# Retuning the FFN phase: modulation-step pacing, weight-tile rotation, vector-queue ordering hints, and w_ffn2 tiles held across the last group's two token ranges

A Trainium2 kernel in Tile, reviewed for correctness before it was run.

## The reference

~~~python
import math
import jax, jax.numpy as jnp
from jax import lax
import numpy as np
D_MODEL = 1024
BATCH = 1
SEQ = 512
DEPTH = 2
GRID_W = 64
CTX_LEN = 256
HEAD_DIM = 64
BRANCH_WIDTH = D_MODEL // 2
FOURIER_GROUP_DIM = 64
FOURIER_GROUPS = BRANCH_WIDTH // FOURIER_GROUP_DIM
CONV_WIDTH = BRANCH_WIDTH
CONV_KERNEL = 31
GQA_Q_HEADS = BRANCH_WIDTH // HEAD_DIM
GQA_GROUP = 4
GQA_KV_HEADS = GQA_Q_HEADS // GQA_GROUP
DIFF_QK_DIM = HEAD_DIM
DIFF_V_DIM = 2 * HEAD_DIM
DIFF_HEADS = BRANCH_WIDTH // DIFF_V_DIM
N_BRANCH = 4
FFN_HIDDEN = -(-8 * D_MODEL // (3 * 256)) * 256
ROPE_BASE = 10000.0
AXIS_ROT_DIM = HEAD_DIM // 2
Q_BLOCK = 128
EPS = 1e-6
LN_EPS = 1e-5
_IN_SIZES = (BRANCH_WIDTH,
             2 * CONV_WIDTH,
             GQA_Q_HEADS * HEAD_DIM,
             GQA_KV_HEADS * HEAD_DIM,
             GQA_KV_HEADS * HEAD_DIM,
             DIFF_HEADS * 2 * DIFF_QK_DIM,
             DIFF_HEADS * 2 * DIFF_QK_DIM,
             DIFF_HEADS * DIFF_V_DIM,
             N_BRANCH * D_MODEL)
IN_COLS = sum(_IN_SIZES)
SPLIT_IDX = tuple(int(v) for v in np.cumsum(_IN_SIZES)[:-1])
kernel_name = "hybrid_gated_dit_block"
def rms_norm(x, g):
    x32 = x.astype(jnp.float32)
    y = x32 * lax.rsqrt(jnp.mean(x32 * x32, axis=-1, keepdims=True) + EPS)
    return (y * g.astype(jnp.float32)).astype(x.dtype)
def layer_norm(x, g, b):
    x32 = x.astype(jnp.float32)
    mu = jnp.mean(x32, axis=-1, keepdims=True)
    var = jnp.mean(jnp.square(x32 - mu), axis=-1, keepdims=True)
    y = (x32 - mu) * lax.rsqrt(var + LN_EPS)
    return (y * g.astype(jnp.float32) + b.astype(jnp.float32)).astype(x.dtype)
def modulate(h, shift, scale):
    return h * (1.0 + scale) + shift
def axial_rope_tables(n_rows):
    row = jnp.repeat(jnp.arange(n_rows, dtype=jnp.float32), GRID_W)
    col = jnp.tile(jnp.arange(GRID_W, dtype=jnp.float32), n_rows)
    inv = ROPE_BASE ** (-jnp.arange(0, AXIS_ROT_DIM, 2, dtype=jnp.float32) / AXIS_ROT_DIM)
    ang = jnp.concatenate([row[:, None] * inv, col[:, None] * inv], axis=-1)
    return jnp.cos(ang), jnp.sin(ang)
def rope(x, cos, sin):
    half = x.shape[-1] // 2
    x32 = x.astype(jnp.float32)
    x1, x2 = x32[..., :half], x32[..., half:]
    return jnp.concatenate([x1 * cos - x2 * sin, x2 * cos + x1 * sin], axis=-1).astype(x.dtype)
def fourier_mix(z):
    b, l, _ = z.shape
    zg = z.reshape(b, l, FOURIER_GROUPS, FOURIER_GROUP_DIM).astype(jnp.float32)
    f = jnp.fft.fft2(zg, axes=(1, 3), norm="ortho").real
    return f.reshape(b, l, BRANCH_WIDTH).astype(z.dtype)
def conformer_conv(z, w, bias, ln_g, ln_b):
    a, g = jnp.split(z, 2, axis=-1)
    u = a * jax.nn.sigmoid(g)
    pad = CONV_KERNEL // 2
    y = lax.conv_general_dilated(u, w[:, None, :].astype(u.dtype), window_strides=(1,),
                                 padding=[(pad, pad)], dimension_numbers=("NWC", "WIO", "NWC"),
                                 feature_group_count=CONV_WIDTH) + bias
    return jax.nn.silu(layer_norm(y, ln_g, ln_b))
def gqa_q(zq, g, cos, sin):
    b, l, _ = zq.shape
    q = rms_norm(zq.reshape(b, l, GQA_Q_HEADS, HEAD_DIM), g).transpose(0, 2, 1, 3)
    if cos is not None:
        q = rope(q, cos, sin)
    return q.reshape(b, GQA_KV_HEADS, GQA_GROUP, l, HEAD_DIM)
def gqa_kv(zk, zv, g, cos, sin):
    b, l, _ = zk.shape
    k = rms_norm(zk.reshape(b, l, GQA_KV_HEADS, HEAD_DIM), g).transpose(0, 2, 1, 3)
    v = zv.reshape(b, l, GQA_KV_HEADS, HEAD_DIM).transpose(0, 2, 1, 3)
    if cos is not None:
        k = rope(k, cos, sin)
    return k, v
def diff_q(zq, cos, sin):
    b, l, _ = zq.shape
    q = zq.reshape(b, l, DIFF_HEADS, 2, DIFF_QK_DIM).transpose(0, 2, 3, 1, 4)
    if cos is not None:
        q = rope(q, cos, sin)
    return q
def diff_kv(zk, zv, cos, sin):
    b, l, _ = zk.shape
    k = zk.reshape(b, l, DIFF_HEADS, 2, DIFF_QK_DIM).transpose(0, 2, 3, 1, 4)
    v = zv.reshape(b, l, DIFF_HEADS, DIFF_V_DIM).transpose(0, 2, 1, 3)
    if cos is not None:
        k = rope(k, cos, sin)
    return k, v
def gqa_attend(q, k, v):
    s = jnp.einsum("bhgqd,bhkd->bhgqk", q, k).astype(jnp.float32) * (HEAD_DIM ** -0.5)
    p = jax.nn.softmax(s, axis=-1).astype(v.dtype)
    return jnp.einsum("bhgqk,bhkd->bhgqd", p, v)
def diff_attend(q, k, v, lam):
    s = jnp.einsum("bhmqd,bhmkd->bhmqk", q, k).astype(jnp.float32) * (DIFF_QK_DIM ** -0.5)
    p = jax.nn.softmax(s, axis=-1)
    w = (p[:, :, 0] - lam * p[:, :, 1]).astype(v.dtype)
    return jnp.einsum("bhqk,bhkd->bhqd", w, v)
def sweep_query_blocks(fn, q):
    *lead, s, d = q.shape
    nb = s // Q_BLOCK
    qb = jnp.moveaxis(q.reshape(*lead, nb, Q_BLOCK, d), -3, 0)
    out = jnp.moveaxis(lax.map(fn, qb), 0, -3)
    return out.reshape(*out.shape[:-3], s, out.shape[-1])
def gqa_merge(o):
    b, _, _, l, d = o.shape
    return o.reshape(b, GQA_Q_HEADS, l, d).transpose(0, 2, 1, 3).reshape(b, l, GQA_Q_HEADS * d)
def diff_merge(o, g, lam_init):
    b, h, l, dv = o.shape
    o = rms_norm(o, g) * (1.0 - lam_init)
    return o.transpose(0, 2, 1, 3).reshape(b, l, h * dv)
def context_keys_values(pc, lp):
    k, v = gqa_kv(pc[3], pc[4], lp["k_norm"], None, None)
    kd, vd = diff_kv(pc[6], pc[7], None, None)
    return (k, v, kd, vd)
def mixer_stream(parts, lp, cos, sin, ctx_kv, lam, lam_init):
    zf, zconv, zgq, zgk, zgv, zdq, zdk, zdv, zgate = parts
    y_four = fourier_mix(zf) @ lp["w_four"]
    y_conv = conformer_conv(zconv, lp["conv_w"], lp["conv_b"], lp["conv_ln_g"], lp["conv_ln_b"]) @ lp["w_conv"]
    q = gqa_q(zgq, lp["q_norm"], cos, sin)
    k, v = gqa_kv(zgk, zgv, lp["k_norm"], cos, sin)
    qd = diff_q(zdq, cos, sin)
    kd, vd = diff_kv(zdk, zdv, cos, sin)
    if ctx_kv is None:
        o_gqa = gqa_attend(q, k, v)
        o_diff = diff_attend(qd, kd, vd, lam)
    else:
        kc, vc, kdc, vdc = ctx_kv
        k_all = jnp.concatenate([k, kc], axis=2)
        v_all = jnp.concatenate([v, vc], axis=2)
        kd_all = jnp.concatenate([kd, kdc], axis=3)
        vd_all = jnp.concatenate([vd, vdc], axis=2)
        o_gqa = sweep_query_blocks(lambda qb: gqa_attend(qb, k_all, v_all), q)
        o_diff = sweep_query_blocks(lambda qb: diff_attend(qb, kd_all, vd_all, lam), qd)
    y_gqa = gqa_merge(o_gqa) @ lp["w_gqa"]
    y_diff = diff_merge(o_diff, lp["diff_norm"], lam_init) @ lp["w_diff"]
    b, l, _ = zgate.shape
    gates = jax.nn.sigmoid(zgate.reshape(b, l, N_BRANCH, D_MODEL))
    ys = jnp.stack([y_four, y_conv, y_gqa, y_diff], axis=2)
    return jnp.sum(gates * ys, axis=2) @ lp["w_out"]
def swiglu(h, w1, w3, w2):
    return (jax.nn.silu(h @ w1) * (h @ w3)) @ w2
def setup_inputs(seed: int = 0) -> dict:
    key = jax.random.key(seed)
    ks = iter(jax.random.split(key, 40))
    def nrm(shape, scale):
        return scale * jax.random.normal(next(ks), shape, jnp.float32)
    def gain(shape):
        return 1.0 + nrm(shape, 0.02)
    L = DEPTH
    return {
        "x": nrm((BATCH, SEQ, D_MODEL), 1.0),
        "c": nrm((BATCH, D_MODEL), 1.0),
        "ctx": nrm((BATCH, CTX_LEN, D_MODEL), 1.0),
        "c_ctx": nrm((D_MODEL,), 1.0),
        "w_ada": nrm((L, D_MODEL, 6 * D_MODEL), 0.5 * D_MODEL ** -0.5),
        "b_ada": nrm((L, 6 * D_MODEL), 0.02),
        "norm_mix": gain((L, D_MODEL)),
        "w_in": nrm((L, D_MODEL, IN_COLS), D_MODEL ** -0.5),
        "w_four": nrm((L, BRANCH_WIDTH, D_MODEL), BRANCH_WIDTH ** -0.5),
        "conv_w": nrm((L, CONV_KERNEL, CONV_WIDTH), CONV_KERNEL ** -0.5),
        "conv_b": nrm((L, CONV_WIDTH), 0.02),
        "conv_ln_g": gain((L, CONV_WIDTH)),
        "conv_ln_b": nrm((L, CONV_WIDTH), 0.02),
        "w_conv": nrm((L, CONV_WIDTH, D_MODEL), CONV_WIDTH ** -0.5),
        "q_norm": gain((L, HEAD_DIM)),
        "k_norm": gain((L, HEAD_DIM)),
        "w_gqa": nrm((L, GQA_Q_HEADS * HEAD_DIM, D_MODEL), (GQA_Q_HEADS * HEAD_DIM) ** -0.5),
        "lam_q1": nrm((L, DIFF_QK_DIM), 0.1),
        "lam_k1": nrm((L, DIFF_QK_DIM), 0.1),
        "lam_q2": nrm((L, DIFF_QK_DIM), 0.1),
        "lam_k2": nrm((L, DIFF_QK_DIM), 0.1),
        "diff_norm": gain((L, DIFF_V_DIM)),
        "w_diff": nrm((L, DIFF_HEADS * DIFF_V_DIM, D_MODEL), (DIFF_HEADS * DIFF_V_DIM) ** -0.5),
        "w_out": nrm((L, D_MODEL, D_MODEL), D_MODEL ** -0.5),
        "norm_ffn": gain((L, D_MODEL)),
        "w_ffn1": nrm((L, D_MODEL, FFN_HIDDEN), D_MODEL ** -0.5),
        "w_ffn3": nrm((L, D_MODEL, FFN_HIDDEN), D_MODEL ** -0.5),
        "w_ffn2": nrm((L, FFN_HIDDEN, D_MODEL), FFN_HIDDEN ** -0.5),
        "final_norm": gain((D_MODEL,)),
    }
def reference(x, c, ctx, c_ctx, w_ada, b_ada, norm_mix, w_in, w_four, conv_w, conv_b, conv_ln_g,
              conv_ln_b, w_conv, q_norm, k_norm, w_gqa, lam_q1, lam_k1, lam_q2, lam_k2, diff_norm,
              w_diff, w_out, norm_ffn, w_ffn1, w_ffn3, w_ffn2, final_norm):
    n_rows = x.shape[1] // GRID_W
    cos, sin = axial_rope_tables(n_rows)
    silu_c = jax.nn.silu(c)
    silu_cc = jax.nn.silu(c_ctx)
    for l in range(DEPTH):
        last = l == DEPTH - 1
        lam_init = 0.8 - 0.6 * math.exp(-0.3 * l)
        lp = dict(w_four=w_four[l], conv_w=conv_w[l], conv_b=conv_b[l], conv_ln_g=conv_ln_g[l],
                  conv_ln_b=conv_ln_b[l], w_conv=w_conv[l], q_norm=q_norm[l], k_norm=k_norm[l],
                  w_gqa=w_gqa[l], diff_norm=diff_norm[l], w_diff=w_diff[l], w_out=w_out[l])
        mod_x = (silu_c @ w_ada[l] + b_ada[l])[:, None, :]
        sh_m, sc_m, g_m, sh_f, sc_f, g_f = jnp.split(mod_x, 6, axis=-1)
        mod_c = silu_cc @ w_ada[l] + b_ada[l]
        csh_m, csc_m, cg_m, csh_f, csc_f, cg_f = jnp.split(mod_c, 6, axis=-1)
        lam = (jnp.exp(jnp.sum(lam_q1[l].astype(jnp.float32) * lam_k1[l].astype(jnp.float32)))
               - jnp.exp(jnp.sum(lam_q2[l].astype(jnp.float32) * lam_k2[l].astype(jnp.float32)))
               + lam_init)
        hx = modulate(rms_norm(x, norm_mix[l]), sh_m, sc_m)
        hc = modulate(rms_norm(ctx, norm_mix[l]), csh_m, csc_m)
        px = jnp.split(hx @ w_in[l], SPLIT_IDX, axis=-1)
        pc = jnp.split(hc @ w_in[l], SPLIT_IDX, axis=-1)
        ctx_kv = context_keys_values(pc, lp)
        x = x + g_m * mixer_stream(px, lp, cos, sin, ctx_kv, lam, lam_init)
        if not last:
            ctx = ctx + cg_m * mixer_stream(pc, lp, None, None, None, lam, lam_init)
            ctx = ctx + cg_f * swiglu(modulate(rms_norm(ctx, norm_ffn[l]), csh_f, csc_f),
                                      w_ffn1[l], w_ffn3[l], w_ffn2[l])
        x = x + g_f * swiglu(modulate(rms_norm(x, norm_ffn[l]), sh_f, sc_f),
                             w_ffn1[l], w_ffn3[l], w_ffn2[l])
    return rms_norm(x, final_norm)
_drawn_inputs = setup_inputs
def setup_inputs(seed=0):
    import zlib
    import numpy as np
    out = dict(_drawn_inputs(seed))
    spreads = {}
    factors = {'norm_mix': 8.0,
     'conv_b': 8.0,
     'conv_ln_g': 8.0,
     'conv_ln_b': 8.0,
     'q_norm': 8.0,
     'k_norm': 8.0,
     'lam_q1': 8.0,
     'lam_k1': 8.0,
     'lam_q2': 3.773,
     'lam_k2': 8.0,
     'diff_norm': 8.0,
     'norm_ffn': 6.673,
     'final_norm': 2.734}
    for name, (base, spread) in spreads.items():
        noise = np.random.default_rng([zlib.crc32(name.encode()), seed]).standard_normal(out[name].shape)
        drawn = base * np.exp(spread * noise) if base else spread * noise
        out[name] = __import__('jax').numpy.asarray(drawn.astype(out[name].dtype))
    for name, factor in factors.items():
        out[name] = (out[name] * factor).astype(out[name].dtype)
    return out
~~~

## The kernel before

This version passed the check below.

Parts that the change does not touch are left out, as marked.

~~~python
import math
from contextlib import ExitStack
import numpy as np
import concourse.bass as bass
import concourse.tile as tile
from concourse import mybir
from concourse.masks import make_identity
from concourse._compat import with_exitstack
F32 = mybir.dt.float32
F32R = mybir.dt.float32r
AF = mybir.ActivationFunctionType
ALU = mybir.AluOpType
AX = mybir.AxisListType
PSUM = bass.MemoryType.PSUM
DRAM = bass.MemoryType.DRAM
P = 128
D = 1024
NC_ = D // P
X = 512
CT = 256
NTOK = X + CT
DEPTH = 2
FF = 2816
NF = FF // P
KT = 31
EPS = 1e-6
LN_EPS = 1e-5
UB = X + KT - 1 + CT + KT - 1
AB = UB - (KT - 1)
CO = X + KT - 1
GF_ = ((0.4, 0.2, 0.2, 0.1, 0.1), (0.3, 0.25, 0.25, 0.1, 0.1))
GK = (0.5, 2.5)
NTP = (5, 7)
FT = ((0, 2), (2, 1))
GAP = 1.5
NTD = (1, 2)
DF_ = ((0.4, 0.25, 0.2, 0.15), (0.55, 0.15, 0.3, 0.0))
NTS = (2, 2)
AJ = 2
NAF = 3
NAN = 4
NAQ = 0
NSL = 4
WB = (0, 3)
PRE = (0.9, 0.9, 0.6, 0.5, 0.5)
OFF_F, OFF_C, OFF_GQ, OFF_GK, OFF_GV, OFF_DQ, OFF_DK, OFF_DV, OFF_G = (
    0, 512, 1536, 2048, 2176, 2304, 2816, 3328, 3840)
def segs(lo, hi):
    out = []
    if lo < X:
        out.append((lo, min(hi, X), 0))
    if hi > X:
        out.append((max(lo, X), hi, 1))
    return out
@with_exitstack
def block_kernel(ctx: ExitStack, tc: tile.TileContext, x, c, ctx_in, c_ctx, w_ada, b_ada, norm_mix, w_in,
                 w_four, conv_w, conv_b, conv_ln_g, conv_ln_b, w_conv, q_norm, k_norm, w_gqa, lam_q1, lam_k1,
                 lam_q2, lam_k2, diff_norm, w_diff, w_out, norm_ffn, w_ffn1, w_ffn3, w_ffn2, final_norm,
                 t_cos, t_sin, t_dft, t_dftc, t_c64, t_s64, out):
    nc = tc.nc
    cp = ctx.enter_context(tc.tile_pool(name="cp", bufs=1))
    hp = ctx.enter_context(tc.tile_pool(name="hp", bufs=1))
    accp = ctx.enter_context(tc.tile_pool(name="accp", bufs=8))
    wp = ctx.enter_context(tc.tile_pool(name="wp", bufs=4))
    tp = ctx.enter_context(tc.tile_pool(name="tp", bufs=3))
    smp = ctx.enter_context(tc.tile_pool(name="smp", bufs=3))
    dp = ctx.enter_context(tc.tile_pool(name="dp", bufs=1, space=DRAM))
    def ttile(n=512, name="t"):
        t = tp.tile([P, 512], F32, tag="t", name=name)
        return t[:, :n]
    ident = cp.tile([P, P], F32, name="ident")
    make_identity(nc, ident)
    ones2 = cp.tile([P, 2], F32, name="ones2")
    nc.vector.memset(ones2, 1.0)
    half2 = cp.tile([P, 2], F32, name="half2")
# ... lines 76 to 78 left out
    mean1 = cp.tile([P, 1], F32, name="mean1")
    nc.vector.memset(mean1, 1.0 / 512)
    mhalf = cp.tile([P, 16], F32, name="mhalf")
    nc.vector.memset(mhalf, -0.5)
    cosT = cp.tile([P, X], F32, name="cosT")
    sinT = cp.tile([P, X], F32, name="sinT")
    cols = cp.tile([P, 4, P], F32, name="cols")
    sil = cp.tile([P, NC_, 32], F32, name="sil")
    neglam = cp.tile([P, DEPTH], F32, name="neglam")
    xd = dp.tile([NC_, P, NTOK], F32, name="xd")
    C_BADA, C_NM, C_NF = 0, 96, 112
    mods = {}
    def col(g, i):
        return cols[:, g, i:i + 1]
    psx = ctx.enter_context(ExitStack())
    lastp = [None]
    lastn = [None]
    AD = {mybir.EngineType.Activation, mybir.EngineType.DVE}
    def ada_steps(l, b, pt, bufs, live=(2, 2, 2)):
# ... lines 98 to 100 left out
        def load(i):
            q, k = chunks[i]
            c0 = b * 2048 + q * 512
            nc.sync.dma_start(raws[i % len(raws)], w_ada[l, k * P:(k + 1) * P, c0:c0 + 512])
        for i in range(len(raws)):
            load(i)
        yield
        for i, (q, k) in enumerate(chunks):
            w = raws[i % len(raws)]
            for r in range(nr):
                s = sil[:, k, r:r + 1]
                with tc.issue_after(lastn[0]):
                    if k:
                        nc.vector.scalar_tensor_tensor(accs[r], w, s, accs[r], op0=ALU.mult, op1=ALU.add)
                    else:
                        nc.vector.tensor_scalar(accs[r], w, s, None, op0=ALU.mult)
            if i + len(raws) < len(chunks):
                load(i + len(raws))
            if k == NC_ - 1:
                for r in range(nr):
                    if q == 0 and r == 0:
                        tbs = pt()
                        if b == 0:
                            mods[l] = cp.tile([P, 48, 2], F32, tag=f"mod{l}", name=f"mod{l}")
                        m = mods[l]
                    tb_ = tbs[(q * nr + r) % len(tbs)]
                    for j in range(4):
                        nc.tensor.transpose(tb_[:, j * P:(j + 1) * P], accs[r][:, j * P:(j + 1) * P], ident)
# ... lines 129 to 133 left out
        for r in range(nr):
            lastp[0] = nc.vector.tensor_add(m[:, b * 16:(b + 1) * 16, r], m[:, b * 16:(b + 1) * 16, r],
                                 cols[:, 0, C_BADA + 48 * l + 16 * b:C_BADA + 48 * l + 16 * (b + 1)]).ins
        def fold(o, cn):
            for r in range(nr):
                nc.vector.tensor_scalar(m[:, o:o + 8, r], m[:, o:o + 8, r], 1.0, None, op0=ALU.add)
                nc.vector.tensor_mul(m[:, o:o + 8, r], m[:, o:o + 8, r], cols[:, 0, cn + 8 * l:cn + 8 * l + 8])
        if b == 0:
# ... lines 142 to 147 left out
    def rstd(stat, n, scale, eps, name="r"):
        v = smp.tile([P, 16], F32, tag="var", name="var")
        nc.vector.tensor_scalar(v[:, :n], stat, scale, eps, op0=ALU.mult, op1=ALU.add)
        r = smp.tile([P, 16], F32, tag="rst", name=name) if name == "r" else smp.tile([P, 12], F32, tag=name, name=name, bufs=2)
        nc.gpsimd.tensor_tensor(r[:, :n], v[:, :n], mhalf[:, :n], op=ALU.pow)
        return r
    def affine(h, k, lo, hi, v, mod, oA, oB, on_act):
        for a, b, rr in segs(lo, hi):
            sc, sh = mod[:, oA + k, rr:rr + 1], mod[:, oB + k, rr:rr + 1]
# ... lines 157 to 162 left out
        lastn[0] = nc.vector.tensor_sub(h[:, 1, k, lo:hi], v, h[:, 0, k, lo:hi]).ins
    def norm_range(bank, xs, h, mod, oA, oB, lo, hi):
        nt = (hi - lo) // P
        acc = ttile(hi - lo, "nacc")
# ... lines 167 to 194 left out
    wpool = [lambda tag, dt, n: wp.tile([P, 4, P], dt, tag=tag, name=tag, bufs=n)]
    def wsplit(st, n):
# ... lines 197 to 200 left out
        return [(wh[:, i], wl[:, i]) for i in range(n)]
    def wload(W, r0, c0, nk):
        res = []
        for kb in range(0, nk, 4):
# ... lines 205 to 209 left out
    def wstage(W, r0, c0):
        s = wp.tile([P, 4, P], F32, tag="ws", name="ws", bufs=3)
        nc.sync.dma_start(s, W[r0:r0 + 4 * P, c0:c0 + P].rearrange("(c p) n -> p c n", p=P))
        return s
    def wchunk(W, r0, c0):
        return wsplit(wstage(W, r0, c0), 4)
    PREC = (OFF_C + 512, OFF_C, OFF_C + 512 + P)
    lastv = [None]
    xT = []
    h = hp.tile([P, 2, NC_, NTOK], F32R, tag="h", name="h")
    first = ExitStack()
    pp = first.enter_context(tc.tile_pool(name="pp", bufs=1, space=PSUM, reuse_waits="tile"))
    def fbank():
        return pp.tile([P, 512], F32, tag="f", name="pf", bufs=2)
    def bank():
        return pp.tile([P, 512], F32, tag="T", name="pT", bufs=2)
    def sbank():
        return pp.tile([P, 2, NTOK], F32, tag="S", name="pS", bufs=1)
    with ExitStack() as st:
        ip = st.enter_context(tc.tile_pool(name="ip", bufs=1, reuse_waits="tile"))
        turn = [0]
        def tb(name):
            turn[0] += 1
            return bank() if turn[0] % 2 else fbank()
        rows = [ip.tile([P, P], F32, name=f"rows{g}") for g in range(4)]
        rc = ip.tile([P, P], F32, name="rc")
        xrow = ip.tile([P, 6, D], F32, name="xrow")
# ... lines 237 to 249 left out
        ccol = smp.tile([P, 16], F32, tag="ccol", name="ccol", bufs=1)
        nc.vector.tensor_copy(ccol, pc[:, :16])
        nc.vector.memset(sil, 0.0)
        th = smp.tile([P, 16], F32, tag="sil", name="th", bufs=1)
# ... lines 254 to 258 left out
        def ada_load(hf):
            ws = []
            for k in range(NC_):
                w = ip.tile([P, 2, 512], F32, tag="wada", name="wada", bufs=10)
                nc.sync.dma_start(w, w8[k * P:(k + 1) * P, 0, :, hf])
                ws.append(w)
            return ws
        def ada_mm(pa, ws, i):
            for k in (2 * i, 2 * i + 1):
                for j in range(2):
# ... lines 269 to 271 left out
        mods[0] = cp.tile([P, 48, 2], F32, tag="mod0", name="mod0")
        sel = ip.tile([P, 2, 2], F32, name="sel")
        bada = ip.tile([P, 2, NC_], F32, name="bada")
# ... lines 275 to 298 left out
        ssum = smp.tile([P, 6], F32, tag="ssum", name="ssum", bufs=1)
        ssq = smp.tile([P, 6, 4], F32, tag="ssq", name="ssq", bufs=1)
        for i in range(NC_):
            xT.append(accp.tile([P, NTOK], F32, tag="acc", name="xn"))
        raws = ip.tile([P, NC_, NTOK], F32, name="raws")
# ... lines 304 to 321 left out
        def whi(s):
            wh = wp.tile([P, 4, P], F32R, tag="wh", name="wh")
            nc.scalar.copy(wh, s)
            return wh
        def wlo(s, wh):
            wl = wp.tile([P, 4, P], F32R, tag="wl", name="wl")
# ... lines 328 to 331 left out
        pres = {}
        def part(k, lo, hi, ws):
            for i, w in enumerate(ws):
                wh, wl = w[k % 4]
# ... lines 336 to 344 left out
        with tc.manual_schedule(engines={mybir.EngineType.PE} | AD):
# ... lines 346 to 366 left out
            pa = pp.tile([P, 512], F32, tag="pv", name="pa", bufs=1)
# ... lines 368 to 405 left out
            pa = pp.tile([P, 512], F32, tag="pv", name="pa", bufs=1)
# ... lines 407 to 453 left out
        lamv = ip.tile([P, 4, DEPTH, 64], F32, name="lamv")
# ... lines 455 to 457 left out
        lq = ip.tile([P, 2, DEPTH, 64], F32, name="lq")
        ls = ip.tile([P, 2, DEPTH], F32, name="ls")
# ... lines 460 to 464 left out
        for l in range(DEPTH):
            li = 0.8 - 0.6 * math.exp(-0.3 * l)
            nc.vector.tensor_scalar(neglam[:, l:l + 1], neglam[:, l:l + 1], -li, None, op0=ALU.add)
    def mm3(o, ws, xh, xl):
        n = len(ws)
        for k in range(n):
# ... lines 471 to 492 left out
    class Stream:
        raw = held = freed = 0
        def dma(self, u):
            W, r0, c0 = u.needs[len(u.raw)]
            t = wp.tile([P, 4, P], F32, tag="ws", name="ws", bufs=3)
# ... lines 498 to 500 left out
        def hi(self, u):
            wh = wp.tile([P, 4, P], F32R, tag="wh", name="wh")
# ... lines 503 to 505 left out
        def lo(self, u):
            i = len(u.wt)
            wl = wp.tile([P, 4, P], F32R, tag="wl", name="wl")
# ... lines 509 to 537 left out
    def mm3u(o, u, i0, nk, xh, xl, rel):
        cols_ = o.shape[-1]
        for k in range(nk):
            wh, wl = u.tile(i0 + k // 4)[k % 4]
# ... lines 542 to 551 left out
    for l in range(DEPTH):
        last = l == DEPTH - 1
        NT = X if last else NTOK
# ... lines 555 to 558 left out
        GF, DF = GF_[l], DF_[l]
        mod = mods[l]
        cw = 1 + l
        with ExitStack() if l else first as st:
            sp = st.enter_context(tc.tile_pool(name="sp", bufs=8, reuse_waits="tile"))
            if l:
                pp = st.enter_context(tc.tile_pool(name="pp", bufs=1, space=PSUM, reuse_waits="tile"))
            def stile(shape, dt=F32, name="s"):
# ... lines 567 to 569 left out
                t = sp.tile([P, 2 * NTOK], dt, tag="s", name=name)
# ... lines 571 to 576 left out
            def etile(n=NTOK, name="e"):
                t = sp.tile([P, NTOK], F32, tag="e", name=name, bufs=3)
                return t[:, :n]
            r52 = [(0, X)] if last else [(0, X), (X, NTOK)]
            NU = X + KT - 1 if last else UB
            NA = X if last else AB
            def utile(n, name):
                return sp.tile([P, NU], F32, tag="u", name=name, bufs=5)[:, :n]
            def pttile():
                t = sp.tile([P, 2, 6, 2 * P], F32R, tag="pt", name="pt", bufs=1)
# ... lines 587 to 595 left out
            def gt_tile(n):
                t = sp.tile([P, halves[0][1]], F32, tag="g", name="tg", bufs=2)
                return t[:, :n]
            def unit(ws, lo, hi):
                o = fbank()
                mm3(o[:, :hi - lo], ws, *hh(lo, hi))
# ... lines 602 to 606 left out
            NTAP = NTP[l]
# ... lines 608 to 626 left out
            if l:
                pres = {}
            def one(i, ws, lo, hi):
                return pres[i, lo] if (i, lo) in pres else unit(ws, lo, hi)
            for cch in range(4):
# ... lines 632 to 652 left out
            NR = 384 if not last else 256
            zs = stile([4, NR], name="zs")
            zd = stile([4, NR], name="zd")
            zm = smp.tile([P, 4, 2], F32, tag="zm", name="zm", bufs=1)
# ... lines 657 to 682 left out
            def gate_units(b, yh):
                def body(u, n):
                    for lo, hi in halves:
                        rel = hi == NT
                        if b == 0 and lo == 0:
                            macc.append(accp.tile([P, NTOK], F32, tag="acc", name="macc"))
# ... lines 689 to 743 left out
            def qk_gqa(u, hs, gcol, isq, res):
                n = hs[-1][1]
                e = sp.tile([P, NT], F32, tag="qe", name="qe", bufs=1) if isq else etile(name="ke")
# ... lines 747 to 798 left out
            def scores(q, k, ks, t, ko, nk):
                S = sbank()
# ... lines 801 to 811 left out
            def row_max(S, nk, scale):
                nm = smp.tile([P, 2], F32, tag="nm", name="nm")
# ... lines 814 to 819 left out
            def exps(S, nk, scale, nm):
                ss = smp.tile([P, 2], F32, tag="ss", name="ss")
# ... lines 822 to 898 left out
            def ytile(name):
                return sp.tile([P, NT], F32, tag="y", name=name, bufs=4 if last else 2)
            def park(ys, name):
                if last:
                    return
                for i in range(2):
                    if i < len(ys) and not isinstance(ys[i], tuple):
                        d = dp.tile([P, NTOK], F32, name=f"{name}{i}")
# ... lines 907 to 945 left out
            ust = sp.tile([P, 2, 3, X], F32, tag="pt", name="us", bufs=1)
# ... lines 947 to 986 left out
            class Filler:
# ... lines 988 to 1041 left out
                def flush(self):
                    self.rest()
                    self.catch_up(object)
            def cost(nmm, rr):
                return sum(nmm * (hi - lo) / 2400.0 for lo, hi in rr)
            steps = [(j, t) for j in range(4) for t in range(nqt)]
# ... lines 1048 to 1061 left out
            def proj_dq(hd, box):
                def body(u):
                    e = sp.tile([P, NT], F32, tag="qe", name="qe", bufs=1)
# ... lines 1065 to 1109 left out
            def park1(ys, i, name):
                if last:
                    return
                d = dp.tile([P, NTOK], F32, name=f"{name}{i}")
# ... lines 1114 to 1116 left out
            ENG = {mybir.EngineType.PE, mybir.EngineType.DVE, mybir.EngineType.Activation}
            with tc.manual_schedule(engines=ENG):
# ... lines 1119 to 1138 left out
                def issue(i):
                    j, t = steps[i]
                    ko, nk = krange(t)
                    S = scores(qbox[j], qbox["k"], (j // 2, j // 2), t, ko, nk)
                    rq = qs[j][1]
                    return row_max(S, nk, rq[:, 2 * t:2 * t + 2])
                def sums(ss):
                    nc.vector.reciprocal(ss, ss)
                    sb = smp.tile([P, 2, 64], F32, tag="sb", name="sb", bufs=2)
# ... lines 1148 to 1156 left out
                for i, (j, t) in enumerate(steps):
# ... lines 1158 to 1195 left out
                    pvs = pp.tile([P, 512], F32, tag="pv", name="pv", bufs=1)
# ... lines 1197 to 1228 left out
                def issue(i):
                    t = steps[i][1]
                    ko, nk = krange(t)
                    S = scores(box["q"], box["k"], (0, 1), t, ko, nk)
                    return row_max(S, nk, 0.125)
                def combine(es, ss, rss):
                    rs = smp.tile([P, 2], F32, tag="rs", name="rs", bufs=5)
                    nc.vector.reciprocal(rs, ss)
                    nc.vector.scalar_tensor_tensor(ss[:, 1:2], rs[:, 1:2], neglam[:, l:l + 1], ss[:, 0:1],
                                                   op0=ALU.mult, op1=ALU.mult)
                    nc.vector.scalar_tensor_tensor(es[0], es[1], ss[:, 1:2], es[0], op0=ALU.mult, op1=ALU.add)
                    rss.append(rs)
                    return es[0]
# ... lines 1242 to 1250 left out
                for i, (hd, t) in enumerate(steps):
                    p = i % nqt
                    if cln is None and not tapq:
                        cln = conv_ln()
                        fill.park(cln, 0.0)
                    if hd == 3 and p == nqt - 1:
                        drain(cln)
                        conv_split(0, 3)
                    if p == 0:
                        o = ytile("yd")
                        yd.append(o)
                        v = box["v"]
                    ko, nk = krange(t)
                    k0, nkt_ = ko // P, nk // P
                    end = p == nqt - 1
                    if not end:
                        nm_ = issue(i + 1)
                        fill.run(wt(t) * DF[0])
# ... lines 1269 to 1273 left out
                    transp(w_, pt5, p % 2, nkt_)
                    if not end:
                        es = exps(*nm_)
                        fill.run(wt(t) * DF[1])
# ... lines 1278 to 1282 left out
                    if p % 2 == 0:
                        pvs = pp.tile([P, 512], F32, tag="pv", name="pv", bufs=1)
                    if p % 2 == 1:
                        for i_, (vi, pi) in enumerate(((0, 0), (1, 0), (0, 1))):
                            for kt in range(nkt_):
                                nc.tensor.matmul(pvs[:, :256], lhsT=v[:, vi, k0 + kt], rhs=pt[:, pi, kt],
                                                 start=(kt == 0 and i_ == 0), stop=(kt == nkt_ - 1 and i_ == 2))
                        clk[0] += nkt_ * 0.32
                        lo = (t - 1) * P
                        for u_ in range(2):
                            nc.tensor.transpose(pvs[:, 256 + u_ * P:256 + (u_ + 1) * P],
                                                rss[p - 1 + u_][:, 0:1].to_broadcast([P, P]), ident)
                    if not end:
                        fill.run(wt(t) * DF[2])
                    if p % 2 == 1:
                        nc.scalar.copy(o[:, lo:lo + 256], pvs[:, :256])
                        nc.vector.tensor_mul(o[:, lo:lo + 256], o[:, lo:lo + 256], pvs[:, 256:])
                    if not end:
                        w_ = combine(*es, rss)
                        run_taps(NTD[l], True)
# ... lines 1303 to 1320 left out
            conv_split(3, 4)
            ada = []
            if True:
                ab = []
                def three():
                    flat = sbank().rearrange("p a b -> p (a b)")
                    return [flat[:, i * 512:(i + 1) * 512] for i in range(3)]
                def abufs():
                    if not ab:
                        ab.extend(utile(512, "wada") for _ in range(5))
                    return ab[:2], ab[2:]
                ada = [ada_steps(l, b, three, abufs, (1, 1, 1) if last else (2, 2, 2)) for b in (1, 2)]
            def dense(units, skip=0):
                for i, u in enumerate(units):
                    for j, c_ in enumerate(u.g):
                        stream.feed([u] + units[i + 1:i + 3])
                        if i >= skip and ada and j % AJ == AJ - 1:
                            try:
                                next(ada[0])
                            except StopIteration:
                                ada.pop(0)
            cu = gate_units(1, yc)
            dense(cu[:2], 2)
# ... lines 1344 to 1347 left out
            dense(gate_units(3, ydh))
            for a in ada:
                drain(a)
        with ExitStack() as st:
            gp = st.enter_context(tc.tile_pool(name="gp", bufs=1, reuse_waits="tile"))
            pf = st.enter_context(tc.tile_pool(name="pf", bufs=1, space=PSUM, reuse_waits="tile"))
            def gbank():
                return pf.tile([P, 512], F32, tag="f", name="pf", bufs=5)
            def tbank():
                return pf.tile([P, 512], F32, tag="T", name="pT", bufs=2)
            fast = not last
            if fast:
                for i in range(3):
                    tbl = gp.tile([P, 2, 4, 384], F32R, tag="tb", name="tb", bufs=3)
                gp.tile([P, 512], F32, tag="wada", name="wada", bufs=4)
                gp.tile([P, 4, P], F32, tag="sq", name="sq", bufs=5)
                gp.tile([P, NTOK], F32, tag="ts", name="ts", bufs=2)
                gp.tile([P, 2, NT], F32R, tag="ga", name="g", bufs=6)
            else:
                gp.tile([P, 512], F32, tag="tf", name="tf", bufs=2)
                gp.tile([P, 512], F32, tag="wada", name="wada", bufs=4)
                gp.tile([P, 2, NT], F32R, tag="ga", name="g", bufs=6)
            if last:
                deep = {"ws": 8, "wh": 3, "wl": 3}
                for tag, n in deep.items():
                    gp.tile([P, 4, P], F32 if tag == "ws" else F32R, tag=tag, name=tag, bufs=n)
                def both(tag, dt, n):
                    wcount[tag] = wcount.get(tag, 0) + 1
                    if tag == "ws" or wcount[tag] % 7 < 3:
                        return gp.tile([P, 4, P], dt, tag=tag, name=tag, bufs=deep[tag])
                    return wp.tile([P, 4, P], dt, tag=tag, name=tag, bufs=4)
                wcount = {}
                wpool[0] = both
            gcount = [6]
            def gtile(name):
                if fast:
                    return gp.tile([P, 2, NT], F32R, tag="ga", name=name, bufs=6)
                i = gcount[0] % 14
                gcount[0] += 1
                return gp.tile([P, 2, NT], F32R, tag="ga" if i < 6 else "gm", name=name, bufs=6 if i < 6 else 8)
            if fast:
                tbl = gp.tile([P, 2, 4, 384], F32R, tag="tb", name="tb", bufs=3)
# ... lines 1390 to 1392 left out
            else:
                mg = [gtile("mg") for n in range(NC_)]
            xT = []
            for lo, hi in oh:
                for n in range(NC_):
                    nc.scalar.copy(mg[n][:, 0, lo:hi], macc[n][:, lo:hi])
                    nc.vector.tensor_sub(mg[n][:, 1, lo:hi], macc[n][:, lo:hi], mg[n][:, 0, lo:hi])
            for n in range(NC_):
                xc = accp.tile([P, NTOK], F32, tag="acc", name="xT")
                nc.gpsimd.dma_start(xc[:, :NT], xd[n, :, :NT])
                xT.append(xc)
            def resid(pu, n, lo, hi, og):
                for a, b, rr in segs(lo, hi):
                    nc.vector.scalar_tensor_tensor(xT[n][:, a:b], pu[:, a - lo:b - lo], mod[:, og + n, rr:rr + 1],
                                                   xT[n][:, a:b], op0=ALU.mult, op1=ALU.add)
            h = hp.tile([P, 2, NC_, NTOK], F32R, tag="h", name="h")
            wb_ = WB[l]
            for ns, rngs in (((range(wb_), oh), (range(wb_, NC_), oh[:1]), (range(wb_, NC_), oh[1:]))):
                for n in ns:
                    ws = wload(w_out[l], 0, n * P, NC_)
                    for lo, hi in rngs:
                        pu = gbank()[:, :hi - lo]
                        mm3(pu, ws, lambda k: mg[k][:, 0, lo:hi], lambda k: mg[k][:, 1, lo:hi])
                        resid(pu, n, lo, hi, 16)
                if len(rngs) == 1 and rngs[0][0] == 0:
                    drain(norm_range(tbank, xT, h, mod, 32, 24, *rngs[0]))
            ada = []
            if not last:
                wb = [gp.tile([P, 512], F32, tag="wada", name="wada", bufs=4) for _ in range(4)]
                ada = [ada_steps(1, b, lambda: [pf.tile([P, 512], F32, tag="ada", name="pa")],
                                 lambda: (wb[:2], wb[2:])) for b in range(1)]
            def ada_next(n):
                for _ in range(n):
                    if ada:
                        try:
                            next(ada[0])
                        except StopIteration:
                            ada.pop(0)
            def ffn_up(f, g, rngs):
                w1 = wload(w_ffn1[l], 0, f * P, NC_)
                w3 = wload(w_ffn3[l], 0, f * P, NC_)
                for lo, hi in rngs:
                    p1 = gbank()[:, :hi - lo]
                    mm3(p1, w1, lambda k: h[:, 0, k, lo:hi], lambda k: h[:, 1, k, lo:hi])
                    t = ttile(hi - lo, "tf") if fast else gp.tile([P, 512], F32, tag="tf", name="tf", bufs=2)[:, :hi - lo]
                    nc.scalar.activation(t, p1, AF.Silu)
                    p3 = gbank()[:, :hi - lo]
                    mm3(p3, w3, lambda k: h[:, 0, k, lo:hi], lambda k: h[:, 1, k, lo:hi])
                    nc.vector.tensor_mul(t, t, p3)
                    nc.scalar.copy(g[:, 0, lo:hi], t)
                    nc.vector.tensor_sub(g[:, 1, lo:hi], t, g[:, 0, lo:hi])
            HT = 384
            tops = {}
            def prepare():
                t3, t2, t4 = [gp.tile([P, 2, 4, HT], F32R, tag="tb", name="tb", bufs=3) for _ in range(3)]
                t1 = h[:, :, 0:4, HT:2 * HT]
                tops.update(T1=t1, T2=t2, T3=t3, T4=t4, B11=h[:, :, 0:4, 0:HT], B21=h[:, :, 4:8, 0:HT],
                            B22=h[:, :, 4:8, HT:2 * HT])
                for k in (0, 2):
                    def blk(i, kb, half):
                        return h[:, i, 4 * kb + k:4 * kb + k + 2, HT * half:HT * (half + 1)]
                    def put(dst, v):
                        nc.scalar.copy(dst[:, 0, k:k + 2], v)
                        nc.vector.tensor_sub(dst[:, 1, k:k + 2], v, dst[:, 0, k:k + 2])
                    u, v = [gp.tile([P, NTOK], F32, tag="ts", name="ts", bufs=2).rearrange("p (k n) -> p k n", k=2)
# ... lines 1458 to 1475 left out
            def sqtile(name):
                sqn[0] += 1
                if sqn[0] % 8 < 3:
                    return wp.tile([P, 4, P], F32, tag="ws", name="ws", bufs=3)
                return gp.tile([P, 4, P], F32, tag="sq", name=name, bufs=5)
            sqn = [2]
            def prod(o, ws, T, start, stop):
                for k in range(4):
                    wh, wl = ws[k]
                    for i, (wt_, x_) in enumerate(((wh, 0), (wh, 1), (wl, 0))):
                        nc.tensor.matmul(o, lhsT=wt_, rhs=T[:, x_, k], start=(start and k == 0 and i == 0),
                                         stop=(stop and k == 3 and i == 2), skip_group_check=not start)
            def quad(W, f, done):
                def raw(r0, c0):
                    t = sqtile("sq")
                    nc.sync.dma_start(t, W[l, r0:r0 + 4 * P, c0:c0 + P].rearrange("(c p) n -> p c n", p=P))
                    return t
                a11 = raw(0, f * P)
# ... lines 1494 to 1501 left out
                A = gbank()[:, :HT]
                prod(A, w, tops["B11"], True, True)
                p1 = ttile(HT, "p1")
                nc.scalar.copy(p1, A)
                w = wsplit(s2, 4)
                nc.gpsimd.tensor_sub(a21, a11, a21)
                B = gbank()[:, :HT]
                prod(B, w, tops["T2"], True, True)
                u2 = ttile(HT, "u2")
                nc.vector.tensor_add(u2, B, p1)
                w = wsplit(a12, 4)
                prod(A, w, tops["B21"], False, True)
# ... lines 1514 to 1516 left out
                prod(B, w, tops["T3"], False, True)
                u3 = ttile(HT, "u3")
                nc.vector.tensor_add(u3, B, p1)
                w = wsplit(s1, 4)
                C = gbank()[:, :HT]
# ... lines 1522 to 1524 left out
                w = wsplit(a22, 4)
                prod(B, w, tops["T4"], False, True)
                nc.vector.tensor_add(p1, B, p1)
                done(1, 0, p1)
                w = wsplit(s2, 4)
                prod(C, w, tops["B22"], False, True)
                nc.vector.tensor_add(u2, C, u2)
                done(0, 1, u2)
            def ffn_pair(f, g0, g1):
                ts = [gp.tile([P, NTOK], F32, tag="ts", name="ts", bufs=2) for _ in range(2)]
                def gate(i, j, src):
                    nc.scalar.activation(ts[i][:, HT * j:HT * (j + 1)], src, AF.Silu)
                def value(i, j, src):
                    o = ts[i][:, HT * j:HT * (j + 1)]
                    nc.vector.tensor_mul(o, o, src)
                quad(w_ffn1, f, gate)
                ada_next(NAQ)
                quad(w_ffn3, f, value)
                ada_next(NAQ)
                for t, g in zip(ts, (g0, g1)):
                    nc.scalar.copy(g[:, 0], t)
                    nc.vector.tensor_sub(g[:, 1], t, g[:, 0])
            def finish(lo, hi):
                nt = (hi - lo) // P
                acc = ttile(hi - lo, "nacc")
                for k in range(NC_):
                    if k == 0:
                        nc.scalar.activation(acc, xT[k][:, lo:hi], AF.Square)
                    else:
                        sq = ttile(hi - lo, "nsq")
                        nc.scalar.activation(sq, xT[k][:, lo:hi], AF.Square)
                        nc.vector.tensor_add(acc, acc, sq)
                    nc.scalar.mul(xT[k][:, lo:hi], xT[k][:, lo:hi], col(3, 48 + k))
                yield
                pst = tbank()
# ... lines 1560 to 1564 left out
                for t in range(nt):
                    for q in range(2):
                        pt = gbank()
                        for k in range(4):
                            nc.tensor.transpose(pt[:, k * P:(k + 1) * P],
                                                xT[4 * q + k][:, lo + t * P:lo + (t + 1) * P], ident)
                        ot = gp.tile([P, 512], F32, tag="wada", name="ot", bufs=4)
                        if q:
                            nc.scalar.mul(ot, pt, r[:, t:t + 1])
                        else:
                            nc.vector.tensor_scalar(ot, pt, r[:, t:t + 1], None, op0=ALU.mult)
                        nc.sync.dma_start(out[0, lo + t * P:lo + (t + 1) * P, q * 512:(q + 1) * 512], ot)
                    yield
            groups = [list(range(0, 8)), list(range(8, 15)), list(range(15, 22))]
            if fast:
                groups = [list(range(0, 4)), list(range(4, 10)), list(range(10, 16)), list(range(16, 22))]
            for gi, grp_ in enumerate(groups):
                gt = []
                for f in grp_:
                    gt.append(gtile("g"))
                todo = [([f], halves) for f in grp_]
                if gi == 0 and last:
                    todo = [(grp_[:NSL], [r]) for r in oh] + todo[NSL:]
                elif gi == 0:
                    todo = [(grp_[:2], [r]) for r in oh] + todo[2:]
                elif fast:
                    todo = []
                for fs, rngs in todo:
                    nr = iter(())
                    if gi == 0 and rngs == [oh[0]]:
                        nr = norm_range(tbank, xT, h, mod, 32, 24, *oh[1])
                        next(nr)
                    for f in fs:
                        ffn_up(f, gt[f - grp_[0]], rngs)
                        next(nr, None)
                    drain(nr)
                prep = prepare() if fast and gi == 0 else iter(())
                if fast and gi:
                    for f in grp_[::2]:
                        ffn_pair(f, gt[f - grp_[0]], gt[f + 1 - grp_[0]])
                lastg = gi == len(groups) - 1
                if lastg:
                    for a in ada:
                        drain(a)
                if lastg and not last:
                    hnext = hp.tile([P, 2, NC_, NTOK], F32R, tag="h", name="h")
                fin = iter(())
                for rngs in ([[r] for r in oh] if lastg else [halves]):
                    for n in range(NC_):
                        if n in (1, 3, 5, 7):
                            next(fin, None)
                        ws = wload(w_ffn2[l], grp_[0] * P, n * P, len(grp_))
                        next(prep, None)
                        if gi or not fast:
                            ada_next(NAN)
                        for lo, hi in rngs:
                            pu = gbank()[:, :hi - lo]
                            mm3(pu, ws, lambda k: gt[k][:, 0, lo:hi], lambda k: gt[k][:, 1, lo:hi])
                            resid(pu, n, lo, hi, 40)
                    if lastg and not last and rngs[0][0] == 0:
                        drain(norm_range(tbank, xT, hnext, mods[l + 1], 8, 0, *rngs[0]))
                    if lastg and last:
                        drain(fin)
                        fin = finish(*rngs[0])
                drain(fin)
            if not last:
                for k in range(NC_):
                    nc.gpsimd.dma_start(xd[k, :, :X], xT[k][:, :X])
def _consts():
    inv = (np.float32(10000.0) ** (-np.arange(0, 32, 2, dtype=np.float32) / np.float32(32))).astype(np.float32)
# ... lines 1635 to 1640 left out
    t_cos = np.tile(cs, (4, 1)).astype(np.float32)
# ... lines 1642 to 1658 left out
_INS = ['x', 'c', 'ctx', 'c_ctx', 'w_ada', 'b_ada', 'norm_mix', 'w_in', 'w_four', 'conv_w', 'conv_b', 'conv_ln_g',
        'conv_ln_b', 'w_conv', 'q_norm', 'k_norm', 'w_gqa', 'lam_q1', 'lam_k1', 'lam_q2', 'lam_k2', 'diff_norm',
        'w_diff', 'w_out', 'norm_ffn', 'w_ffn1', 'w_ffn3', 'w_ffn2', 'final_norm']
_CONSTS = ['t_cos', 't_sin', 't_dft', 't_dftc', 't_c64', 't_s64']
_OUTS = [((1, X, D), 'float32')]
def kernel(**inputs):
# ... lines 1665 to 1669 left out
    for name in _INS + _CONSTS:
        a = np.ascontiguousarray(consts[name] if name in consts else inputs[name])
        arrays[f"in_{name}_dram"] = a
        args.append(nc.dram_tensor(f"in_{name}_dram", a.shape, mybir.dt.from_np(a.dtype), kind="ExternalInput").ap())
    for i, (shape, dtype) in enumerate(_OUTS):
        args.append(nc.dram_tensor(f"out_{i}_dram", shape, mybir.dt.from_np(np.dtype(dtype)), kind="ExternalOutput").ap())
    with tile.TileContext(nc, schedule_with_timeline_sim=True) as tc:
        block_kernel(tc, *args)
    r = _run(nc, [arrays], core_ids=[0])
    return r.results[0]["out_0_dram"]
~~~

## The change

The change spreads the next layer's modulation work more evenly through the first layer's FFN and packs it more densely into the last layer's gate units. Ordering hints keep that side work and the block-product preparation behind the FFN's own vector instructions. In the last layer, raw and split weights rotate over the slots of both weight pools, so loading can start in the long-lived pool before the phase-local one is free. In the first layer's last FFN group, the split w_ffn2 tiles for six of eight output chunks are kept in the block-product buffers, so the second token range need not reload and split them.

~~~diff
--- before.py
+++ after.py
@@ -37,10 +37,10 @@
 DF_ = ((0.4, 0.25, 0.2, 0.15), (0.55, 0.15, 0.3, 0.0))
 NTS = (2, 2)
 AJ = 2
 NAF = 3
-NAN = 4
-NAQ = 0
+NAN = 1
+NAQ = 2
 NSL = 4
 WB = (0, 3)
 PRE = (0.9, 0.9, 0.6, 0.5, 0.5)
 OFF_F, OFF_C, OFF_GQ, OFF_GK, OFF_GV, OFF_DQ, OFF_DK, OFF_DV, OFF_G = (
@@ -1333,9 +1333,9 @@
             def dense(units, skip=0):
                 for i, u in enumerate(units):
                     for j, c_ in enumerate(u.g):
                         stream.feed([u] + units[i + 1:i + 3])
-                        if i >= skip and ada and j % AJ == AJ - 1:
+                        if i >= skip and ada and (last or j % AJ == AJ - 1):
                             try:
                                 next(ada[0])
                             except StopIteration:
                                 ada.pop(0)
@@ -1372,11 +1372,12 @@
                 for tag, n in deep.items():
                     gp.tile([P, 4, P], F32 if tag == "ws" else F32R, tag=tag, name=tag, bufs=n)
                 def both(tag, dt, n):
                     wcount[tag] = wcount.get(tag, 0) + 1
-                    if tag == "ws" or wcount[tag] % 7 < 3:
+                    own = 3 if tag == "ws" else 4
+                    if (wcount[tag] - 1) % (own + deep[tag]) >= own:
                         return gp.tile([P, 4, P], dt, tag=tag, name=tag, bufs=deep[tag])
-                    return wp.tile([P, 4, P], dt, tag=tag, name=tag, bufs=4)
+                    return wp.tile([P, 4, P], dt, tag=tag, name=tag, bufs=own)
                 wcount = {}
                 wpool[0] = both
             gcount = [6]
             def gtile(name):
@@ -1402,10 +1403,12 @@
                 nc.gpsimd.dma_start(xc[:, :NT], xd[n, :, :NT])
                 xT.append(xc)
             def resid(pu, n, lo, hi, og):
                 for a, b, rr in segs(lo, hi):
-                    nc.vector.scalar_tensor_tensor(xT[n][:, a:b], pu[:, a - lo:b - lo], mod[:, og + n, rr:rr + 1],
-                                                   xT[n][:, a:b], op0=ALU.mult, op1=ALU.add)
+                    o = nc.vector.scalar_tensor_tensor(xT[n][:, a:b], pu[:, a - lo:b - lo], mod[:, og + n, rr:rr + 1],
+                                                       xT[n][:, a:b], op0=ALU.mult, op1=ALU.add)
+                    if fast and og == 40:
+                        lastn[0] = o.ins
             h = hp.tile([P, 2, NC_, NTOK], F32R, tag="h", name="h")
             wb_ = WB[l]
             for ns, rngs in (((range(wb_), oh), (range(wb_, NC_), oh[:1]), (range(wb_, NC_), oh[1:]))):
                 for n in ns:
@@ -1439,11 +1442,28 @@
                     p3 = gbank()[:, :hi - lo]
                     mm3(p3, w3, lambda k: h[:, 0, k, lo:hi], lambda k: h[:, 1, k, lo:hi])
                     nc.vector.tensor_mul(t, t, p3)
                     nc.scalar.copy(g[:, 0, lo:hi], t)
-                    nc.vector.tensor_sub(g[:, 1, lo:hi], t, g[:, 0, lo:hi])
+                    o = nc.vector.tensor_sub(g[:, 1, lo:hi], t, g[:, 0, lo:hi])
+                    if fast:
+                        lastn[0] = o.ins
             HT = 384
             tops = {}
+            kept = {}
+            def wkeep(r0, n, nk):
+                if n % 2 == 0:
+                    kept["t"] = gp.tile([P, 2, 4, HT], F32R, tag="tb", name="wk", bufs=3)
+                flat = kept["t"].rearrange("p a k n -> p (a k n)")
+                d = flat[:, (n % 2) * 1536:(n % 2) * 1536 + 1536].rearrange("p (a k n) -> p a k n", a=2, n=P)
+                for kb in range(0, nk, 4):
+                    m = min(4, nk - kb)
+                    t = wpool[0]("ws", F32, 3)
+                    nc.sync.dma_start(t[:, :m], w_ffn2[l, r0 + kb * P:r0 + (kb + m) * P, n * P:(n + 1) * P]
+                                      .rearrange("(c p) n -> p c n", p=P))
+                    nc.scalar.copy(d[:, 0, kb:kb + m], t[:, :m])
+                    nc.vector.tensor_sub(d[:, 1, kb:kb + m], t[:, :m], d[:, 0, kb:kb + m])
+                kept[n] = [(d[:, 0, k], d[:, 1, k]) for k in range(nk)]
+                return kept[n]
             def prepare():
                 t3, t2, t4 = [gp.tile([P, 2, 4, HT], F32R, tag="tb", name="tb", bufs=3) for _ in range(3)]
                 t1 = h[:, :, 0:4, HT:2 * HT]
                 tops.update(T1=t1, T2=t2, T3=t3, T4=t4, B11=h[:, :, 0:4, 0:HT], B21=h[:, :, 4:8, 0:HT],
@@ -1527,9 +1547,9 @@
                 nc.vector.tensor_add(p1, B, p1)
                 done(1, 0, p1)
                 w = wsplit(s2, 4)
                 prod(C, w, tops["B22"], False, True)
-                nc.vector.tensor_add(u2, C, u2)
+                lastn[0] = nc.vector.tensor_add(u2, C, u2).ins
                 done(0, 1, u2)
             def ffn_pair(f, g0, g1):
                 ts = [gp.tile([P, NTOK], F32, tag="ts", name="ts", bufs=2) for _ in range(2)]
                 def gate(i, j, src):
@@ -1612,12 +1632,15 @@
                 for rngs in ([[r] for r in oh] if lastg else [halves]):
                     for n in range(NC_):
                         if n in (1, 3, 5, 7):
                             next(fin, None)
-                        ws = wload(w_ffn2[l], grp_[0] * P, n * P, len(grp_))
-                        next(prep, None)
-                        if gi or not fast:
-                            ada_next(NAN)
+                        if fast and lastg and n < 6:
+                            ws = kept[n] if n in kept else wkeep(grp_[0] * P, n, len(grp_))
+                        else:
+                            ws = wload(w_ffn2[l], grp_[0] * P, n * P, len(grp_))
+                        with tc.issue_after(lastn[0]) if fast and gi == 0 else ExitStack():
+                            next(prep, None)
+                        ada_next(NAN)
                         for lo, hi in rngs:
                             pu = gbank()[:, :hi - lo]
                             mm3(pu, ws, lambda k: gt[k][:, 0, lo:hi], lambda k: gt[k][:, 1, lo:hi])
                             resid(pu, n, lo, hi, 40)
~~~

## The check

The check is the build for the chip, then a run in the instruction-level simulator with its race detector on. The run must end, and the outputs must be finite and agree with the reference within bounds. The ways it can end:

A. it passes
B. a data race: two accesses to the same memory (SBUF, PSUM or DRAM) that nothing orders, a PSUM bank conflict among them
C. a semaphore race: a wait that different increments can meet, or an increment or clear that is not ordered with a wait and can change what the wait sees
D. deadlock or hang: instructions wait on each other for ever, whether the build finds the cycle, the simulator stops, or the run times out
E. NaN or inf turns up in an output or on the way
F. wrong values: finite, but they differ from the reference by more than the check allows
G. a read of memory that was never written or still holds another tile's data, or an access out of bounds
H. the build refuses the kernel: no space, an operand or instruction that the hardware rules do not allow, or a check of the builder such as low-precision accumulation
I. the chip stops the program with an error

## The review, before the run

**Kept weights (`wkeep`), the newest storage and the least trusted place.**
- Size: a `tb` tile holds 2·4·384 = 3072 elements. Each `n` takes 1536 = 2·6·128, so `rearrange(... a=2, n=P)` gives k = 6. The last fast group is `range(16, 22)`, so nk = 6 and the fit is exact.
- Initialisation: `kb` is 0 with m = 4, then 4 with m = 2. All six hi and six lo blocks are written before `kept[n]` is returned. Only `t[:, :m]` is read from the staging tile.
- Slots: n = 0..5 makes three new tiles on a tag with `bufs=3`. Its earlier tenants are `tbl` and T2, T3, T4. The last readers of T2, T3 and T4 are the `prod` calls in the last group's `ffn_pair` loop, traced before the first `wkeep`; `tbl` is last read by the `w_out` matmuls, earlier still. `prepare` ran in group 0, and nothing asks for `tb` later, so three live tiles meet three slots.
- Second pass: n < 6 finds its key and n = 6, 7 reloads. `kept` is rebuilt per layer and used only under `fast`, so layer 1 cannot see stale entries.
- Ordering: the lo write reads the hi write, and both precede the matmuls through tracked overlaps. Two `n` share a tile in disjoint halves. The first write carries the slot wait behind the tensor engine's old reads, and later lo writes follow through their hi copies.
- Values: `mm3` gets the same list of (hi, lo) pairs, from an F32R copy and an F32R difference as in the staged path.

**Rotation in `both`.**
- `wh` and `wl` have period 7: four from `wp`, then three from `gp`. `ws` has period 11: three, then eight. Any window of one period asks for exactly the slots that exist.
- The most held at once is `w1` plus `w3`: four `wh` and four `wl`. A window of four never needs more than 4 + 3.
- Bufs match the existing tags (3 for `ws`, 4 for `wh`/`wl`), so no space is added. Stream tiles in `wp` have their users earlier in the trace.

**Ordering hints.**
- Each new `lastn[0]` is a vector instruction already traced: a `resid` with `og == 40`, the `tensor_sub` in `ffn_up`, or the last `u2` add in `quad`. Edges run from later to earlier instructions, so the hints form no cycle among themselves.
- The hinted instructions use `accs`, `w`, `sil`, `ts`, `h` and T tiles. The targets write `xT`, `g` or `u2`, so no hint stands in for a needed data wait.
- `with A if cond else ExitStack()` parses as intended. `lastn[0]` is set by then, because group 0 runs `ffn_up` first.

**Modulation pacing.**
- Each part has four q by eight k chunks, 32 plus the opening load. Calls before the last group's drain are 8 + (12 + 8) + (12 + 8) + 12 = 60. Any remainder is drained before `norm_range` reads `mods[l + 1]`.
- Starting in group 0 needs `wada` (four tiles, four slots) and the `ada` bank. PSUM is 5 + 2 + 1 = 8 banks, as before.
- Steps between the two quads touch neither `ts` nor banks A, B, C. Transposes into the `ada` bank cannot clear another group's accumulation bits; the Trainium skill's page "PSUM — Partial Sum Buffer" confines that clearing to one bank and its written quadrants.
- In layer 1, `dense` takes a step at every unit part from unit `skip` on, while `ada` lasts. It still follows `conv_split(3, 4)`, with `nr` = 1, so three raws and one accumulator are written out of five `u` slots. `three()` reuses the single S tile after the scores are finished.

**Shapes and numerics.** Modulation arithmetic, FFN sums and residual order per element are unchanged. The remaining exposure is the lines left out, mainly `prepare`'s middle and the units between the two visible `dense` calls. The change alters only when steps run there.

Chances: A 88%, B 2%, C 1%, D 4%, E 0.5%, F 1.5%, G 1%, H 1.5%, I 0.5%.

Forecast: A

## The result

The version passed the check. It also gave the right result on a Trainium2 chip.

## Which parts matter

Each of these was run through the same check:

- the change without its part at lines 41 to 42 (from `NAN = 4`) of the kernel before: passed the check
- the change without its part at lines 1376 to 1378 (from `if tag == "ws" or wcount[tag] % 7 < 3:`) of the kernel before: passed the check

## Why

The version passed the check and gave the right result on the chip. The two runs with a part left out also passed, one with the old `NAN`/`NAQ` values and one with the old choice of pool in `both`. Neither part is therefore needed for correctness. The other changes (`wkeep`, the hints, the denser `dense` calls, `ada_next(NAN)` without its guard) were present in all three simulator passes, but no run isolates them. For those the argument is read from the code.

**Kept weights.** `kept["t"] = gp.tile([P, 2, 4, HT], F32R, tag="tb", name="wk", bufs=3)` runs only for even `n`, and the caller tests `n < 6`. That gives three tiles for three slots, all live from the first token range into the second. The earlier tenants T2, T3 and T4 are last read by the `prod` calls of the last group's `ffn_pair` loop, which comes first in the code, and Tile orders the reuse behind those reads.

With `n < 8` the fourth tile's first write, in range one at `n` = 6, would wait for the first tile's slot. That slot's last readers are range-two matmuls, which follow the range-one `n` = 6 matmuls on the tensor engine. Those matmuls need the fourth tile, so the two would wait on each other (not run).

The size is exact: 2·4·384 = 3072 elements, and 1536 per `n` is 2·6·128. The last fast group is `range(16, 22)`, six blocks. A seven-block group would need 1792 elements per `n` and would not fit (not run). Blocks 0–3 and 4–5 are both written before `kept[n]` is read, so no kept byte is read unwritten.

**Rotation in `both`.** `if (wcount[tag] - 1) % (own + deep[tag]) >= own:` gives four `wp` tiles then three `gp` tiles for `wh` and `wl`, and three then eight for `ws`. `ffn_up` holds four `wh` and four `wl` at once, two each for `w1` and `w3`, and any four consecutive requests land in different slots. Sending every `wh` to the three `gp` slots would make the fourth wait for a `w1` tile. If `w1` is used again for a later range, that wait ends only after the matmuls of that range that read the tile (not run).

**Pacing.** The visible calls before the drain in the last group number 8 + 20 + 20 + 12 = 60. Whatever remains is finished by `for a in ada:` / `drain(a)`, which stands before `norm_range` reads `mods[l + 1]`. The run with `NAN = 4` and `NAQ = 0` also passed, so passing the check does not rest on the new values.

Steps between the two quads transpose into the `ada` bank, while `prod(A, w, tops["B21"], False, True)` reopens a sum in an `f` bank. The Trainium skill's page "PSUM — Partial Sum Buffer" confines clearing of the accumulation bits to one bank and the quadrants written. If a transpose were written into such a bank between two `prod` calls on the same sum, its clear could lose the partial sum (not run).

**Hints.** Each `lastn[0]` is a vector instruction that stands earlier in the code than what is queued behind it, so the edges all point backwards. They set order on one engine and replace no data wait.

**What is not settled.** The middle of `prepare`, the chunk list of `ada_steps` and the units between the two visible `dense` calls are left out above. No timing is shown, so the gain from the retuning is unknown.

## On a chip

The version did run on a Trainium2 chip and gave the right result, so nothing about correctness stays open for that run. How many chip runs there were, and whether the retuning is faster, is not shown.

## The review in hindsight

The forecast of A was right. The deciding step was the slot count in "`wkeep`": "n = 0..5 makes three new tiles on a tag with `bufs=3`", taken together with the last readers of T2, T3 and T4 lying earlier in the code. Those tiles were the only new long-lived storage, and the count with those last readers argues against a slot deadlock on the `tb` tag, while Tile orders each reuse behind the old reads.

The rotation check took a window of the four tiles held at once against the slots of each pool, four and three, which is the right comparison. The passing run with the old rule shows that the new rule was not needed for correctness.

There is one small gap. "Each part has four q by eight k chunks, 32 plus the opening load" is stated as fact, though the lines that build `chunks` are left out. The visible `q * 512`, `b * 2048` and `k * P` make it likely. The forecast did not depend on it, because the review also names the drain before `norm_range`, and the run with `NAN = 4` and `NAQ = 0` passed under another pacing.

## What to carry to other kernels

When tiles are kept across a second pass, count the tiles that are live at once against the tag's `bufs`, and find the last reader of every earlier tenant in code order. When requests rotate over two pools and the tiles held at once are always consecutive requests, take every run of consecutive requests as long as the largest number held at once, and compare each pool's share of it with that pool's slots. When side work is paced by counts, look for a drain before its first consumer, so that the result is complete whatever the count, and check the buffers and banks that a step uses at each place where it can now run. When that side work writes PSUM between accumulating matmuls, check that it does not write the bank and quadrants of an unfinished sum, because by the Trainium skill's page "PSUM — Partial Sum Buffer" a group's first matmul there clears that sum's accumulation bits.
